# A change to a kernel

A Trainium2 kernel in Tile. Each change is traced through the code before it is run; then its result is given, and at the end why.

## The inputs

From the reference program:

~~~python
D_MODEL = 1024
BATCH = 1
SEQ = 256
DEPTH = 2
N_A_LAYERS = DEPTH // 2
N_B_LAYERS = DEPTH - N_A_LAYERS
S5_GROUP = 16
S5_GROUPS = D_MODEL // S5_GROUP
S5_STATE = 64
DT_MIN = 1e-3
DT_MAX = 1e-1
N_HEADS = 16
HEAD_DIM = D_MODEL // N_HEADS
Q_BLOCK = 128
N_EXPERT_GROUPS = 4
EXPERTS_PER_GROUP = 8
N_EXPERTS = N_EXPERT_GROUPS * EXPERTS_PER_GROUP
TOP_K = 2
D_EXPERT = D_MODEL // 4
EPS = 1e-6
NEG = -1e30
kernel_name = "yoco_s5_fox_hier_moe_adaln"
~~~

The reference program's inputs, by name, type and shape:

~~~text
x: float32 [1, 256, 1024]
c: float32 [1, 1024]
ln_g: float32 [2, 2, 1024]
ada_w: float32 [2, 2, 1024, 3072]
ada_b: float32 [2, 2, 3072]
s5_w_in: float32 [1, 1024, 1024]
s5_lambda_re: float32 [1, 64, 64]
s5_lambda_im: float32 [1, 64, 64]
s5_log_dt: float32 [1, 64]
s5_b_re: float32 [1, 64, 64, 16]
s5_b_im: float32 [1, 64, 64, 16]
s5_c_re: float32 [1, 64, 16, 64]
s5_c_im: float32 [1, 64, 16, 64]
s5_d: float32 [1, 1024]
s5_w_out: float32 [1, 1024, 2048]
kv_g: float32 [1024]
kv_ada_w: float32 [1024, 2048]
kv_ada_b: float32 [2048]
kv_w: float32 [1024, 2064]
kv_fb: float32 [16]
k_norm_g: float32 [64]
fox_w_qg: float32 [1, 1024, 2048]
fox_q_norm_g: float32 [1, 64]
fox_w_o: float32 [1, 1024, 1024]
moe_wg: float32 [2, 1024, 4]
moe_bg: float32 [2, 4]
moe_we: float32 [2, 1024, 32]
moe_be: float32 [2, 32]
moe_w1: float32 [2, 32, 1024, 256]
moe_w3: float32 [2, 32, 1024, 256]
moe_w2: float32 [2, 32, 256, 1024]
~~~

## The kernel

This version passes the check below. Parts that the changes do not touch are left out, as marked.

~~~python
import math
from contextlib import ExitStack
from types import SimpleNamespace
import concourse.bass as bass
import concourse.tile as tile
from concourse import mybir
from concourse._compat import with_exitstack
from concourse.masks import make_identity
F32 = mybir.dt.float32
F32R = mybir.dt.float32r
BF = mybir.dt.bfloat16
I32 = mybir.dt.int32
AF = mybir.ActivationFunctionType
OP = mybir.AluOpType
AX = mybir.AxisListType.X
PSUM = bass.MemoryType.PSUM
D = 1024
T = 256
KD = 8
NE = 32
CAP = 32
NQ = NE // 4
EPS = 1e-6
BIG = 1e30
MAGIC = 12582912.0
LN2_HI = 0.693145751953125
LN2_LO = 1.4286067653e-06
C_C, C_LNG, C_KVG, C_ADAB, C_FB = 0, 8, 40, 48, 136
C_KG, C_QG = 137, 138
C_RB, C_LRE, C_LIM, C_LDT, C_GB, C_S5D, C_N = 140, 212, 244, 276, 308, 340, 356
@with_exitstack
def trunk(ctx: ExitStack, tc: tile.TileContext, A, out, ring=10, ring2=4, ring3=5, ring4=3, ring5=4, lpb=2, TK=2):
    nc = tc.nc
    V, S, G, PE = nc.vector, nc.scalar, nc.gpsimd, nc.tensor
    ENGINES = {e.engine for e in (V, S, G, PE)}
    const = ctx.enter_context(tc.tile_pool(name="const", bufs=1))
    small = ctx.enter_context(tc.tile_pool(name="small", bufs=2))
    wpool = ctx.enter_context(tc.tile_pool(name="ring", bufs=ring))
    slots = [wpool] * ring
    turn_ = [0]
    psum = ctx.enter_context(tc.tile_pool(name="psum", bufs=1, space=PSUM))
    def acc_tile():
        return psum.tile([128, 512], F32, tag="acc", name="acc", bufs=4)
    def mm_tile():
        return psum.tile([128, 512], F32, tag="mm", name="mm", bufs=4)
    ahead, later = [], []
    def new_slot():
        turn_[0] = (turn_[0] + 1) % len(slots)
        return slots[turn_[0]].tile([128, 2048], F32, tag="w", name="w")
    def fetch(src):
        t = new_slot()
        nc.sync.dma_start(t, src)
        return t
    def block(name, *idx):
        for i, (b, t) in enumerate(ahead):
            if b == (name, idx):
                del ahead[i]
                return t
        if (name, idx) in later:
            later.remove((name, idx))
        return fetch(A[name][idx])
    def prefetch(name, *idx):
        ahead.append(((name, idx), fetch(A[name][idx])))
    def set_slots(*pools):
        at = sorted(((j + 0.5) / n, i) for i, (_, n) in enumerate(pools) for j in range(n))
        slots[:] = [pools[i][0] for _, i in at]
    def grow(es, name, n, side="left"):
        pool = es.enter_context(tc.tile_pool(name=name, bufs=n, side=side))
        extra.append((pool, n))
        set_slots((wpool, ring), *extra)
    extra = []
    def shrink():
        extra.clear()
        set_slots((wpool, ring))
    cols = const.tile([128, C_N], F32, name="cols")
    nc.scalar.dma_start(cols, A["cols"])
    h = const.tile([128, 2, D], F32, name="h")
    nc.scalar.dma_start(h, A["x"].rearrange("(i p) d -> p i d", p=128))
    smallw = const.tile([128, KD, 88], F32, name="smallw")
    ident = const.tile([128, 128], F32, name="ident")
    make_identity(nc, ident)
    tri = const.tile([128, 128], F32, name="tri")
    trib = const.tile([128, 128], BF, name="trib")
    onesb = const.tile([128, 128], BF, name="onesb")
    V.memset(onesb, 1.0)
    ones = const.tile([128, 128], F32, name="ones")
    V.memset(ones, 1.0)
    slot = const.tile([128, CAP], F32, name="slot")
    G.iota(slot, pattern=[[1, CAP]], base=1, channel_multiplier=0, allow_small_or_imprecise_dtypes=True)
    desc = const.tile([128, NE], F32, name="desc")
    G.iota(desc, pattern=[[-1, NE]], base=NE, channel_multiplier=0, allow_small_or_imprecise_dtypes=True)
    nhalf = const.tile([128, 16], F32, name="nhalf")
    V.memset(nhalf, -0.5)
    hpi = const.tile([128, 1], F32, name="hpi")
    V.memset(hpi, math.pi / 2)
    sc = const.tile([128, KD], F32, name="sc")
    S.activation(sc, cols[:, C_C:C_C + KD], AF.Silu)
    sc32 = const.tile([128, KD, 32], F32, name="sc32")
    V.tensor_copy(sc32, sc[:, :, None].to_broadcast([128, KD, 32]))
    diag = const.tile([128, 32], F32, name="diag")
    for q in range(4):
        r = slice(32 * q, 32 * q + 32)
        G.tensor_copy(diag[r, :], ident[r, r])
    def bands(w):
        return w.rearrange("p (k q i) -> p q k i", q=4, i=32)
    def as_columns(ps, n, dst, bias):
        t = small.tile([128, 512], F32, tag="rows", name="bandsum", bufs=1)
        v = t[:, 0:32 * n].rearrange("p (k i) -> p k i", i=32)
        V.tensor_tensor(v, ps[:, 0:32 * n].rearrange("p (k i) -> p k i", i=32),
                        diag[:, None, :].to_broadcast([128, n, 32]), op=OP.mult)
        V.tensor_reduce(dst, v, axis=AX, op=OP.add)
        V.tensor_tensor(dst, dst, bias, op=OP.add)
    def ada_cols(name, bias, lng, sh, g):
        ps = mm_tile()
        for k in range(KD):
            w = bands(block(name, k))
            for q in range(4):
                PE.matmul(ps[32 * q:32 * q + 32, :], sc32[:, k, :], w[:, q], start=k == 0, stop=k == KD - 1)
            if k < KD - 1:
                yield
        m = small.tile([128, 16], F32, tag="mod", name="mod")
        as_columns(ps, 16, m, cols[:, bias:bias + 16])
        V.tensor_copy(sh, m[:, 0:8])
        V.scalar_tensor_tensor(g, m[:, 8:16], 1.0, cols[:, lng:lng + 8], op0=OP.add, op1=OP.mult)
        yield
    pick = const.tile([128, 2, 128], F32, name="pick")
# ... lines 127 to 129 left out
    def ada_cols_pe(name, j, put):
        ps = mm_tile()
        for b, w in enumerate([block(name, j, b) for b in range(4)]):
            for kk in range(2):
                for q in range(4):
                    PE.matmul(ps[32 * q:32 * q + 32, 0:256], sc32[:, 2 * b + kk, :],
                              bands(w[:, 1024 * kk:1024 * kk + 1024])[:, q],
                              start=b + kk == 0, stop=b == 3 and kk == 1)
        put(ps)
        yield
    def ada_gate_pe(name, j, li, gbc, at_once=False):
        ps = mm_tile() if at_once else acc_tile()
        rows = small.tile([128, 512], F32, tag="rows", name="rows", bufs=1)
        G.memset(rows, 0.0)
        for n in range(2):
            nc.scalar.dma_start(rows[32 * n:32 * n + 1, :], A["gbias"][li, n:n + 1, :])
        for b, w in enumerate([block(name, j, b) for b in range(4)]):
            for q in range(4):
                PE.matmul(ps[32 * q:32 * q + 32, :], sc32[:, 2 * b + q // 2, :], w[:, 512 * q:512 * q + 512],
                          start=b == 0, stop=b == 3)
            if not at_once:
                yield
        ins = V.tensor_tensor(rows, ps, rows, op=OP.add)
        if not at_once:
            tc.keep_in_program_order(ins)
        yield
        for n in range(2):
            pt = mm_tile()
            PE.matmul(pt, pick[:, n, :], rows, start=True, stop=True)
            S.activation(gbc[:, 512 * n:512 * n + 512], pt, AF.Copy)
    def silu_row(pool):
        o = pool.tile([128, D], F32, name="scr")
        for n in range(2):
            pt = mm_tile()
            for k in range(4):
                PE.matmul(pt[:, 128 * k:128 * k + 128], sc[:, 4 * n + k:4 * n + k + 1].to_broadcast([128, 128]), ident,
                          start=True, stop=True)
            S.activation(o[:, 512 * n:512 * n + 512], pt, AF.Copy)
        return o
    def ada_cols_v(name, j, sc_row, dst, bias, lng=None):
        for b in range(4):
            w = block(name, j, b)
            for c in range(2):
                wc = w[:, 1024 * c:1024 * c + 1024]
                V.tensor_tensor_reduce(wc, wc, sc_row, 1.0, 0.0, op0=OP.mult, op1=OP.add,
                                       accum_out=dst[:, 2 * b + c:2 * b + c + 1])
                yield
        V.tensor_tensor(dst, dst, cols[:, bias:bias + 8], op=OP.add)
        if lng is not None:
            V.scalar_tensor_tensor(dst, dst, 1.0, cols[:, lng:lng + 8], op0=OP.add, op1=OP.mult)
    def as_shift(bias, sh):
        return lambda ps: as_columns(ps, 8, sh, cols[:, bias:bias + 8])
    def as_gain(bias, lng, g):
        def put(ps):
            as_columns(ps, 8, g, cols[:, bias + 8:bias + 16])
            V.scalar_tensor_tensor(g, g, 1.0, cols[:, lng:lng + 8], op0=OP.add, op1=OP.mult)
        return put
    def run(g, n=99):
        for _ in range(n):
            if next(g, 0) == 0:
                return
    def mod_tiles(name):
        return (const.tile([128, KD], F32, name="sh" + name), const.tile([128, KD], F32, name="g" + name))
    def gate_tile(pool):
        return pool.tile([128, D], F32, tag="gbc", name="gbc", bufs=1)
    def new_ssq():
        return small.tile([128, 2, 2], F32, tag="ssq", name="ssq")
    def square(ssq, i, n):
        S.activation(mm_tile(), h[:, i, 512 * n:512 * n + 512], AF.Square, accum_out=ssq[:, i, n:n + 1])
    def rms(ssq, xs, i):
        ms = small.tile([128, 1], F32, tag="ms", name="ms")
        V.tensor_scalar(ms, ssq[:, i, 0:1], 1.0 / D, EPS, op0=OP.mult, op1=OP.add)
        V.scalar_tensor_tensor(ms, ssq[:, i, 1:2], 1.0 / D, ms, op0=OP.mult, op1=OP.add)
        rstd = small.tile([128, 1], F32, tag="rstd", name="rstd")
        G.tensor_tensor(rstd, ms, nhalf[:, 0:1], op=OP.pow)
        V.tensor_scalar(xs[:, i, :], h[:, i, :], rstd, None, op0=OP.mult)
    def across(xs, kk, pt):
        for k2 in range(2):
            k = 2 * kk + k2
            for i in range(2):
                PE.transpose(pt[:, 256 * k2 + 128 * i:256 * k2 + 128 * i + 128],
                             xs[:, i, 128 * k:128 * k + 128], ident)
        return pt
    def modulate(xs, sh, g, dst, done=None):
        for kk in range(4):
            pt = done[kk] if done else across(xs, kk, mm_tile())
            o = dst(kk)
            for k2 in range(2):
                k = 2 * kk + k2
                src = pt[:, 256 * k2:256 * k2 + 256]
                if k2 % 2:
                    V.tensor_scalar(o[:, k2, :], src, g[:, k:k + 1], sh[:, k:k + 1], op0=OP.mult, op1=OP.add)
                else:
                    S.activation(o[:, k2, :], src, AF.Identity, bias=sh[:, k:k + 1], scale=g[:, k:k + 1])
    def add(src, i, n):
        s = slice(512 * n, 512 * n + 512)
        V.tensor_tensor(h[:, i, s], src, h[:, i, s], op=OP.add)
    def add_gated(src, gbc, i, n, pool, tag="res", bufs=2):
        t = pool.tile([128, 512], F32, tag=tag, name=tag, bufs=bufs)
        V.tensor_tensor(t, src, gbc[:, 512 * n:512 * n + 512], op=OP.mult)
        add(t, i, n)
    def exp_parts(pool, x, shape, both=True):
        def t(n):
            return pool.tile(shape, F32, tag="ex" + n, name="ex" + n, bufs=1)
        n, f, p, e = t("n"), t("f"), t("p"), t("e")
        ei = pool.tile(shape, I32, tag="exi", name="exi", bufs=1)
        V.tensor_scalar(n, x, 1.0 / math.log(2.0), MAGIC, op0=OP.mult, op1=OP.add)
        V.tensor_scalar(n, n, -MAGIC, -126.0, op0=OP.add, op1=OP.max)
        V.tensor_scalar(n, n, 127.0, None, op0=OP.min)
# ... lines 239 to 244 left out
        V.tensor_scalar(e, n, 127.0, 8388608.0, op0=OP.add, op1=OP.mult)
        V.tensor_copy(ei, e)
        two = ei.bitcast(F32)
        V.tensor_tensor(p, p, two, op=OP.mult)
        return p, two
    def router(l, sh, g):
        sw = smallw[:, :, 16 + 36 * l:52 + 36 * l]
        c36 = small.tile([128, 36], F32, tag="c36", name="c36", bufs=1)
        t = small.tile([128, 512], F32, tag="rows", name="wsh", bufs=1)[:, :36 * KD].rearrange("p (k e) -> p k e", e=36)
        V.tensor_tensor(t, sw, sh[:, :, None].to_broadcast([128, KD, 36]), op=OP.mult)
        V.tensor_reduce(c36, t.rearrange("p k e -> p e k"), axis=AX, op=OP.add)
        pc = mm_tile()
        PE.matmul(pc[:, :36], ones, c36, start=True, stop=True)
        V.tensor_tensor(c36, pc[:, :36], cols[:, C_RB + 36 * l:C_RB + 36 * l + 36], op=OP.add)
        V.tensor_tensor(sw, sw, g[:, :, None].to_broadcast([128, KD, 36]), op=OP.mult)
        return c36
    orders = [[(n, (l, q, j)) for q in range(NQ) for n, m in (("wa", 8), ("wb", 4)) for j in range(m)]
              for l in range(2)]
    def load(l):
        while orders[l] and len(ahead) < len(slots) - 1:
            n, i = orders[l].pop(0)
            prefetch(n, *i)
    def moe(l, sh, g, gbc, c36, slots_):
        es = ExitStack()
        if slots_:
            grow(es, f"ring2{l}", slots_)
        ma = es.enter_context(tc.tile_pool(name=f"moe{l}", bufs=1))
        def rows_tile(n):
            return ma.tile([128, KD, 128], F32, tag="xg", name=n, bufs=3)
        hTs = [rows_tile("hT") for _ in range(2)]
        sw = smallw[:, :, 16 + 36 * l:52 + 36 * l]
        mb = []
        rstd = ma.tile([128, 2], F32, name="rstds")
        def across(i, n):
            pt = mm_tile()
            for k4 in range(4):
                k = 4 * n + k4
                PE.transpose(pt[:, 128 * k4:128 * k4 + 128], h[:, i, 128 * k:128 * k + 128], ident)
            o = hTs[i][:, 4 * n:4 * n + 4, :]
            src = pt.rearrange("p (k t) -> p k t", k=4)
            if i:
                V.tensor_copy(o, src)
            else:
                S.activation(o, src, AF.Copy)
        def norm(ssq):
            ms = small.tile([128, 2], F32, tag="ms2", name="ms2")
            V.tensor_scalar(ms, ssq[:, :, 0], 1.0 / D, EPS, op0=OP.mult, op1=OP.add)
            V.scalar_tensor_tensor(ms, ssq[:, :, 1], 1.0 / D, ms, op0=OP.mult, op1=OP.add)
            G.tensor_tensor(rstd, ms, nhalf[:, 0:2], op=OP.pow)
        def t2(n, w):
            return ma.tile([128, 2, w], F32, name=n)
# ... lines 296 to 299 left out
        selb = ma.tile([128, 2, NE], BF, name="selb")
        pls = []
        def logits(i, n):
            if not pls:
                pls.append(acc_tile())
            for k in range(4 * n, 4 * n + 4):
                PE.matmul(pls[0][:, 64 * i:64 * i + 36], hTs[i][:, k, :], sw[:, k],
                          start=k == 0 and i == 0, stop=k == KD - 1, skip_group_check=True)
        def route_tile(pl, i):
            V.scalar_tensor_tensor(lg[:, i], pl[:, 64 * i:64 * i + 36], rstd[:, i:i + 1], c36, op0=OP.mult, op1=OP.add)
            yield
            gl = lg[:, i, 0:4]
            def rank_first(x, w, mx):
                V.tensor_reduce(mx[:, i], x, axis=AX, op=OP.max)
                yield
                V.scalar_tensor_tensor(cand[:, i, 0:w], x, mx[:, i], desc[:, NE - w:], op0=OP.is_equal, op1=OP.mult)
                yield
                V.tensor_reduce(top[:, i], cand[:, i, 0:w], axis=AX, op=OP.max)
                yield
# ... lines 319 to 335 left out
        def weigh():
            V.tensor_tensor(ge, lg[:, :, 0:4], gm.to_broadcast([128, 2, 4]), op=OP.subtract)
            V.tensor_tensor(e2, m2, m1, op=OP.subtract)
            S.activation(ge, ge, AF.Exp)
            S.activation(e2, e2, AF.Exp)
            pr = mm_tile()
            PE.matmul(pr[:, 0:32], trib, selb[:, 0, :], start=True, stop=True)
            PE.matmul(pr[:, 32:64], onesb, selb[:, 0, :], start=True, stop=False)
            PE.matmul(pr[:, 32:64], trib, selb[:, 1, :], start=False, stop=True)
            PE.matmul(pr[:, 64:96], onesb, selb[:, 0, :], start=True, stop=False)
            PE.matmul(pr[:, 64:96], onesb, selb[:, 1, :], start=False, stop=True)
            V.scalar_tensor_tensor(rk.rearrange("p i e -> p (i e)"), pr[:, 0:64], 1.0,
                                   selb.rearrange("p i e -> p (i e)"), op0=OP.add, op1=OP.mult)
            most = ma.tile([128, 1], F32, name="most")
            mosti = ma.tile([128, 1], I32, name="mosti")
# ... lines 351 to 353 left out
        def gate_values():
            V.tensor_reduce(gs, ge, axis=AX, op=OP.add)
            V.scalar_tensor_tensor(r1, e2, 1.0, gs, op0=OP.add, op1=OP.mult)
            V.reciprocal(w1, r1)
            V.tensor_tensor(e2, e2, w1, op=OP.mult)
            for i in range(2):
                V.tensor_scalar(gates[:, i], o1[:, i], w1[:, i], None, op0=OP.mult)
                V.scalar_tensor_tensor(gates[:, i], o2[:, i], e2[:, i], gates[:, i], op0=OP.mult, op1=OP.add)
        scs, xgs, Ps, acc = {}, {}, {}, []
        shp = [128, 4, CAP]
        def place(q):
            P = mb[0].tile([128, 2, 4, CAP], F32, tag="P", name="P", bufs=2)
            Pr = mb[0].tile([128, 2, 4, CAP], F32, tag="Pr", name="Pr", bufs=1)
            e = slice(4 * q, 4 * q + 4)
            for i in range(2):
                V.tensor_tensor(P[:, i], slot[:, None, :].to_broadcast(shp), rk[:, i, e, None].to_broadcast(shp),
                                op=OP.is_equal)
                V.tensor_scalar(Pr[:, i], P[:, i], rstd[:, i:i + 1], None, op0=OP.mult)
            Ps[q] = P, Pr
        def gather(q):
            Pr = Ps[q][1]
            xg = xgs[q] = rows_tile("xg")
            for n in range(2):
                px = mm_tile()
                for c4 in range(4):
                    c = 4 * n + c4
                    for i in range(2):
                        PE.matmul(px[:, 128 * c4:128 * c4 + 128], h[:, i, 128 * c:128 * c + 128],
                                  Pr[:, i].rearrange("p a b -> p (a b)"), start=i == 0, stop=i == 1)
                for c4 in range(4):
                    c = 4 * n + c4
                    src = px[:, 128 * c4:128 * c4 + 128]
                    if c4 % 2:
                        V.tensor_scalar(xg[:, c], src, g[:, c:c + 1], sh[:, c:c + 1], op0=OP.mult, op1=OP.add)
                    else:
                        S.activation(xg[:, c], src, AF.Identity, bias=sh[:, c:c + 1], scale=g[:, c:c + 1])
        def spread(q):
            P = Ps.pop(q)[0]
            e = slice(4 * q, 4 * q + 4)
            pS = mm_tile()
            for i in range(2):
                V.tensor_tensor(P[:, i], P[:, i], gates[:, i, e, None].to_broadcast(shp), op=OP.mult)
                PE.transpose(pS[:, 128 * i:128 * i + 128], P[:, i].rearrange("p a b -> p (a b)"), ident)
            Sc = scs[q] = mb[0].tile([128, T], F32, tag="Sc", name="Sc", bufs=2)
            V.tensor_copy(Sc, pS[:, :T])
        def turned(a):
            pa = mm_tile()
            for f in range(2):
                PE.transpose(pa[:, 128 * f:128 * f + 128], a[:, 128 * f:128 * f + 128], ident)
            aT = mb[0].tile([128, 256], F32, tag="aT", name="aT", bufs=2)
            V.tensor_copy(aT, pa[:, 0:256])
            return aT
        def first(q, between):
            xg = xgs.pop(q)
            ph = mm_tile()
            for k in range(KD):
                w = block("wa", l, q, k)
                for s in range(4):
                    PE.matmul(ph[32 * s:32 * s + 32, :], xg[:, k, 32 * s:32 * s + 32],
                              w[:, 512 * s:512 * s + 512], start=k == 0, stop=k == KD - 1)
                if k in between:
                    between[k]()
            a = mb[0].tile([128, 256], F32, tag="a", name="a", bufs=2)
            S.activation(a, ph[:, 0:256], AF.Silu)
            V.tensor_tensor(a, a, ph[:, 256:512], op=OP.mult)
            return a
        def second(q, aT, y, n):
            py = mm_tile()
            for f in range(2):
                w = block("wb", l, q, 2 * n + f)
                for s in range(4):
                    PE.matmul(py[32 * s:32 * s + 32, :], aT[:, 128 * f + 32 * s:128 * f + 32 * s + 32],
                              w[:, 512 * s:512 * s + 512], start=f == 0, stop=f == 1)
            c = slice(512 * n, 512 * n + 512)
            V.tensor_tensor(y[:, c], py, gbc[:, c], op=OP.mult)
        def scatter(q, y, n, done=None):
            for i in range(2):
                PE.matmul(acc[i][n], scs[q][:, 128 * i:128 * i + 128], y[:, 512 * n:512 * n + 512],
                          start=q == 0, stop=q == NQ - 1, skip_group_check=True)
                if done:
                    done(i, n, acc[i][n])
        def overflow(rv):
            with tc.If(rv > CAP):
                gov = t2("gov", NE)
                V.tensor_scalar(gov, rk, float(CAP) + 0.5, None, op0=OP.is_gt)
                V.tensor_tensor(gov, gov, gates, op=OP.mult)
                hnT = [rows_tile("hnT") for _ in range(2)]
                for i in range(2):
                    x = mb[0].tile([128, D], F32, tag="y", name="xn", bufs=2)
                    V.tensor_scalar(x, h[:, i], rstd[:, i:i + 1], None, op0=OP.mult)
                    for kk in range(2):
                        pt = mm_tile()
                        for k4 in range(4):
                            k = 4 * kk + k4
                            o = pt[:, 128 * k4:128 * k4 + 128]
                            PE.transpose(o, x[:, 128 * k:128 * k + 128], ident)
                            V.tensor_scalar(hnT[i][:, k, :], o, g[:, k:k + 1], sh[:, k:k + 1],
                                            op0=OP.mult, op1=OP.add)
                with tc.For_i(0, NQ, 1) as q:
                    gcol = t2("gcol", 4)
                    nc.sync.dma_start(gcol, gov.rearrange("p i (q s) -> p i q s", s=4)[:, :, bass.ds(q, 1), :]
                                      .rearrange("p i o s -> p i (o s)"))
                    for s in range(4):
                        c = slice(512 * s, 512 * s + 512)
                        def part(name, j):
                            w = mb[0].tile([128, 2, 512], F32, tag="y", name="ow", bufs=2)
                            nc.sync.dma_start(w, A[name][l, bass.ds(q, 1), 2 * j:2 * j + 2, :, c]
                                              .rearrange("o k p n -> p (o k) n"))
                            return w
                        ph = [mm_tile() for _ in range(2)]
                        for kp in range(4):
                            w = part("wa", kp)
                            for i in range(2):
                                for kk in range(2):
                                    PE.matmul(ph[i], hnT[i][:, 2 * kp + kk, :], w[:, kk],
                                              start=kp + kk == 0, stop=kp == 3 and kk == 1)
                        aTs = []
                        for i in range(2):
                            a = mb[0].tile([128, 256], F32, tag="a", name="oa", bufs=2)
                            S.activation(a, ph[i][:, 0:256], AF.Silu)
                            V.scalar_tensor_tensor(a, a, gcol[:, i, s:s + 1], ph[i][:, 256:512],
                                                   op0=OP.mult, op1=OP.mult)
                            aTs.append(turned(a))
                        for n in range(2):
                            w = part("wb", n)
                            py = [mm_tile() for _ in range(2)]
                            for f in range(2):
                                for i in range(2):
                                    PE.matmul(py[i], aTs[i][:, 128 * f:128 * f + 128], w[:, f],
                                              start=f == 0, stop=f == 1)
                            for i in range(2):
                                add_gated(py[i], gbc, i, n, mb[0], "y", 2)
        def start(gated, ssq, fill, after):
            with tc.manual_schedule(engines=ENGINES):
                steps = [gated(i) for i in range(2)]
                for st in steps:
                    next(st)
                for i, st in enumerate(steps):
                    next(st)
                    across(i, 1)
                    square(ssq, i, 1)
                    logits(i, 1)
                after()
                mb.append(es.enter_context(tc.tile_pool(name=f"moeb{l}", bufs=1, side="right")))
                norm(ssq)
                step(fill, 4)
                for _ in zip(*[route_tile(pls[0], i) for i in range(2)]):
                    pass
                mosti = weigh()
                place(0)
                gather(0)
                gate_values()
            load(l)
            return mosti
        def experts(mosti, fill, done, tail=()):
            y = None
            for q in range(NQ):
                last = q == NQ - 1
                work = {}
                if last:
                    scatter(q - 1, y, 1)
                    overflow(nc.values_load(mosti[0:1, 0:1], min_val=0, max_val=T))
                elif q:
                    work[1] = lambda y=y: scatter(q - 1, y, 1)
                a = first(q, work)
                if q == 0:
                    step(fill, 99)
                    acc[:] = [[acc_tile() for _ in range(2)] for _ in range(2)]
                if not last:
                    place(q + 1)
                    gather(q + 1)
                spread(q)
                aT = turned(a)
                y = mb[0].tile([128, D], F32, tag="y", name="y", bufs=2)
                second(q, aT, y, 0)
                if last:
                    scatter(q, y, 0, done)
                second(q, aT, y, 1)
                if last:
                    scatter(q, y, 1, done)
                else:
# ... lines 535 to 547 left out
    def step(work, n=1):
        for _ in range(n):
            while work and next(work[0], 0) == 0:
                work.pop(0)
    t32 = [128, 32]
    uy = ExitStack()
    yp = uy.enter_context(tc.tile_pool(name="uy", bufs=1, side="right"))
    gb00 = gate_tile(yp)
    uT = yp.tile([128, 8, T], F32, name="uT")
    s5 = ExitStack()
    sp = s5.enter_context(tc.tile_pool(name="s5", bufs=1))
    hnT = sp.tile([128, KD, T], F32, name="hnT")
    braw = sp.tile([128, 2, 32, 32], F32, name="braw")
    craw = sp.tile([128, 2, 32, 32], F32, name="craw")
    hp = ExitStack()
    hpool = hp.enter_context(tc.tile_pool(name="hn0", bufs=1))
# ... lines 564 to 567 left out
    jmp = hpool.tile([128, 128], F32, name="jmp")
    G.iota(jmp, pattern=[[1, 128]], base=0, channel_multiplier=-1, allow_small_or_imprecise_dtypes=True)
    def st(n):
        return sp.tile(t32, F32, name=n)
# ... lines 572 to 574 left out
    def turn(x):
        V.tensor_scalar(rnd, x, MAGIC, -MAGIC, op0=OP.add, op1=OP.add)
        V.tensor_tensor(x, x, rnd, op=OP.subtract)
    TWO_PI = 2 * math.pi * (1 - 1e-7)
    p, two = exp_parts(sp, ldt, t32)
    V.tensor_tensor(dt, p, two, op=OP.add)
    V.tensor_tensor(th, lim, dt, op=OP.mult)
    V.tensor_scalar(th, th, 1.0 / (2 * math.pi), None, op0=OP.mult)
    turn(th)
    V.tensor_scalar(th2, th, 2.0, None, op0=OP.mult)
    turn(th2)
    V.tensor_scalar(tE, th, 128.0, None, op0=OP.mult)
    turn(tE)
    cosT = sp.tile([128, 32, 64], F32, name="cosT")
    sinT = sp.tile([128, 32, 64], F32, name="sinT")
    tix = sp.tile([128, 64], F32, name="tix")
# ... lines 591 to 598 left out
    V.tensor_tensor(z, lre, dt, op=OP.mult)
    p, two = exp_parts(sp, z, t32)
    V.tensor_tensor(mag, p, two, op=OP.add)
    V.scalar_tensor_tensor(em1, two, -1.0, p, op0=OP.add, op1=OP.add)
    V.tensor_tensor(mag2, mag, mag, op=OP.mult)
# ... lines 604 to 616 left out
    xs = hpool.tile([128, 2, D], F32, name="xs")
# ... lines 618 to 620 left out
    are, aim = st("are"), st("aim")
    kre = sp.tile([128, 2, 32], F32, name="kre")
    kim = sp.tile([128, 2, 32], F32, name="kim")
    Ere, Eim = st("Ere"), st("Eim")
    V.tensor_tensor(hs, hs, hs, op=OP.mult)
    V.tensor_tensor(hE, hE, hE, op=OP.mult)
    V.tensor_scalar(am1, hs, -2.0, 1.0, op0=OP.mult, op1=OP.add)
    V.tensor_tensor(are, am1, mag, op=OP.mult)
    V.tensor_tensor(am1, am1, em1, op=OP.mult)
    V.scalar_tensor_tensor(am1, hs, -2.0, am1, op0=OP.mult, op1=OP.add)
    V.tensor_tensor(aim, mag, sin1, op=OP.mult)
    V.tensor_scalar(hE, hE, -2.0, 1.0, op0=OP.mult, op1=OP.add)
    V.tensor_tensor(Ere, hE, mag2, op=OP.mult)
    V.tensor_tensor(Eim, sE, mag2, op=OP.mult)
    V.tensor_tensor(den, lre, lre, op=OP.mult)
    V.tensor_tensor(tmp, lim, lim, op=OP.mult)
    V.tensor_tensor(den, den, tmp, op=OP.add)
    V.reciprocal(den, den)
    V.tensor_tensor(cre, am1, lre, op=OP.mult)
    V.tensor_tensor(tmp, aim, lim, op=OP.mult)
    V.tensor_tensor(cre, cre, tmp, op=OP.add)
    V.tensor_tensor(cre, cre, den, op=OP.mult)
    V.tensor_tensor(cim, aim, lre, op=OP.mult)
    V.tensor_tensor(tmp, am1, lim, op=OP.mult)
    V.tensor_tensor(cim, cim, tmp, op=OP.subtract)
    V.tensor_tensor(cim, cim, den, op=OP.mult)
# ... lines 647 to 652 left out
    half = sp.tile([128, 2], F32, name="half")
# ... lines 654 to 656 left out
    keep = sp.tile([128, 2, 64], F32, name="keep")
    V.memset(keep, 1.0)
    V.memset(keep[:, :, 0:1], 0.0)
    V.tensor_scalar(tri, jmp, 0.0, None, op0=OP.is_ge)
    V.tensor_scalar(trib, jmp, 0.0, None, op0=OP.is_gt)
# ... lines 662 to 668 left out
    modulate(xs, sh00, g00, lambda kk: hnT[:, 2 * kk:2 * kk + 2, :], turned_xs)
    def drive_u(m, ps):
        if m not in wu and m // 2 not in wu:
            wu[m // 2] = block("win", m // 2)
        w = wu[m // 2].rearrange("p (k c) -> p k c", k=8)
        for k in range(KD):
            for hh in range(2):
                for v in range(2):
                    c0 = 128 * (m % 2) + 64 * hh
                    PE.matmul(ps[64 * v:64 * v + 64, 128 * hh:128 * hh + 128], w[:, k, c0:c0 + 64], hnT[:, k, v::2],
                              start=k == 0 and hh == 0, stop=k == KD - 1, skip_group_check=True)
        S.activation(uT[:, m, :], ps[:, :T], AF.Copy)
# ... lines 681 to 683 left out
    lp = s5.enter_context(tc.tile_pool(name="s5loop", bufs=1))
# ... lines 685 to 691 left out
    kds = [sp.tile([128, 2, 2, 64], F32, name=f"kd{j}") for j in range(2)]
# ... lines 693 to 698 left out
    def prepare_b(m):
        p4 = slice(4 * m, 4 * m + 4)
        ab = lp.tile([128, 2, 2, 2, 2, 32], F32, tag="ab", name="ab", bufs=1)
        t1 = lp.tile([128, 2, 4, 32], F32, tag="abt", name="abt", bufs=1)
        t2 = lp.tile([128, 2, 4, 32], F32, tag="abu", name="abu", bufs=1)
# ... lines 704 to 707 left out
        def halves(x):
            return x.rearrange("p (h q) c -> p h (q c)", h=2)
        def at(ri, v):
            return ab[:, ri, :, v].rearrange("p h q c -> p h (q c)")
# ... lines 712 to 716 left out
    def flip_b(m):
        pt = mm_tile()
        ab = bzs[m]
        for hh in range(2):
            for ri in range(2):
                o = 256 * hh + 128 * ri
                PE.transpose(pt[:, o:o + 128], ab[:, ri, hh].rearrange("p v q c -> p (v q c)"), ident)
        bz = bzs[m] = lp.tile([128, 2, 2, 2, 128], F32, tag="bz", name="bz", bufs=1)
        for pr in range(2):
            S.activation(bz[:, pr].rearrange("p v r s -> p (v r s)"), pt, AF.Copy, scale=half[:, pr:pr + 1])
    def prepare_c(m):
        p4 = slice(4 * m, 4 * m + 4)
        cz = lp.tile([128, 3, 2, 4, 32], F32, tag="cz", name="cz", bufs=2)
        t1 = lp.tile([128, 2, 2, 4, 32], F32, tag="ct1", name="ct1", bufs=1)
        t2 = lp.tile([128, 2, 2, 4, 32], F32, tag="ct2", name="ct2", bufs=1)
# ... lines 732 to 746 left out
    def direct(m, pk):
        cz, _ = czs[m]
        for q in range(4):
            o = slice(32 * (q % 2), 32 * (q % 2) + 32)
            for ri in range(2):
                PE.matmul(pk[o, 32 * (q // 2):32 * (q // 2) + 32], braw[:, ri, 4 * m + q, :], cz[:, ri, 0, q, :],
                          start=ri == 0, stop=ri == 1)
    def direct_d(m, pk):
        kd = czs[m][1]
        for q in range(2):
            r = slice(32 * q, 32 * q + 32)
            V.tensor_tensor(kd[r, :, 0, r], pk[r, 0:64].rearrange("p (h c) -> p h c", h=2), kd[r, :, 0, r], op=OP.add)
    def drive(m):
        m1 = lp.tile([128, 2, 2, 4, 64], F32, tag="m1", name="m1", bufs=lpb)
        m2 = lp.tile([128, 2, 2, 4, 64], F32, tag="m2", name="m2", bufs=lpb)
# ... lines 762 to 776 left out
    def scan(m, hf):
        m1, m2 = ms_[m][:2]
        if not hf:
            rt = lp.tile([128, 2, 4, 64], F32, tag="rt", name="rt", bufs=1)
# ... lines 781 to 786 left out
        if not hf:
            p4 = slice(4 * m, 4 * m + 4)
            carry = lp.tile([128, 2, 4], F32, tag="carry", name="carry", bufs=2)
            c2 = lp.tile([128, 2, 4], F32, tag="c2", name="c2", bufs=2)
# ... lines 791 to 797 left out
    def turn_back(m):
        m1, m2, _ = ms_[m]
        p4 = slice(4 * m, 4 * m + 4)
        for dst, tab in ((m1, cosT), (m2, sinT)):
            V.tensor_tensor(dst.rearrange("p h r a j -> p (h r) a j"), m2.rearrange("p h r a j -> p (h r) a j"),
                            tab[:, None, p4, :].to_broadcast([128, 4, 4, 64]), op=OP.mult)
# ... lines 804 to 822 left out
    def value(m):
        if m % 2 == 0:
            wval[m // 2] = block("woutv", m // 2)
        for t in range(2):
            for n in range(2):
                c0 = 1024 * (m % 2) + 512 * n
                PE.matmul(val[t][n], uT[:, m, 128 * t:128 * t + 128], wval[m // 2][:, c0:c0 + 512],
                          start=m == 0, stop=m == 7)
# ... lines 831 to 859 left out
    M = moe(0, sh01, g01, gb01, router(0, sh01, g01), ring2)
    step(side, 99)
    gp = uy.enter_context(tc.tile_pool(name="gate", bufs=1, side="right"))
    vg = gp.tile([128, 2, D], F32, name="vg")
    uH, uL = (gp.tile([128, KD, T], F32R, name=n) for n in ("uH", "uL"))
# ... lines 865 to 868 left out
    def split_u(m):
        S.activation(uH[:, m], uT[:, m], AF.Copy)
        V.tensor_tensor(uL[:, m], uT[:, m], uH[:, m].bitcast(F32), op=OP.subtract)
    def split_w(w):
        o = gp.tile([128, 2, 512], F32R, tag="ws", name="ws", bufs=3)
        S.activation(o[:, 0], w, AF.Copy)
        V.tensor_tensor(o[:, 1], w, o[:, 0].bitcast(F32), op=OP.subtract)
        return o
    def gated(pg, i, n):
        sg = gp.tile([128, 512], F32, tag="sg", name="sg", bufs=2)
        S.activation(sg, pg, AF.Sigmoid)
        yield
        V.tensor_tensor(sg, sg, vg[:, i, 512 * n:512 * n + 512], op=OP.mult)
        add(sg, i, n)
        yield
# ... lines 884 to 910 left out
    def after():
        uy.close()
        grow(more, "ring3", ring3, "right")
    mosti = M.start(lambda i: gated(pg[i], i, 1), ssq, fill, after)
    ssq2 = new_ssq()
    def add_square(i, n, src):
        add(src, i, n)
        square(ssq2, i, n)
# ... lines 919 to 923 left out
    ap = es.enter_context(tc.tile_pool(name="heads", bufs=1))
    e2 = ExitStack()
    tp = e2.enter_context(tc.tile_pool(name="fox", bufs=1, side="right"))
    ev = ExitStack()
    vp = ev.enter_context(tc.tile_pool(name="values", bufs=1, side="right"))
# ... lines 929 to 934 left out
    VP = [9, 9, 4, 3]
# ... lines 936 to 940 left out
    def quarters(b):
        return (0, 2, 1, 3) if b == ("wo", 3) else range(4)
    def split_next():
# ... lines 944 to 953 left out
        o = tp.tile([128, 2, 512], F32R, tag="ws", name="ws", bufs=3)
# ... lines 955 to 957 left out
    def quarter():
        while len(ready) < 3 and (todo or rest_blocks or rest):
            split_next()
        turns[0] += 1
        if turns[0] % VP[turns[0] // 20 % 4] == 0:
            step(vwork)
        return ready.pop(0)
    between = []
    def tick(n=1):
        for _ in range(n):
            while between and next(between[0], 0) == 0:
                between.pop(0)
    def hn_parts(xs, sh, g, also=None):
        o = tp.tile([128, KD, 2, T], F32R, tag="hn", name="hn", bufs=1)
# ... lines 972 to 976 left out
        for kk in range(4):
            xf = tp.tile([128, 2, T], F32, tag="xf", name="xf", bufs=2)
# ... lines 979 to 991 left out
    xs = tp.tile([128, 2, D], F32, tag="xs", name="xs", bufs=1)
# ... lines 993 to 997 left out
    kn = ap.tile([128, 2, 16, 66], F32, name="kn")
    qn = ap.tile([128, 2, 16, 66], F32, name="qn")
    v = vp.tile([128, 2, D], F32, name="v")
    G.memset(kn[:, :, :, 65:66], 1.0)
    G.memset(qn[:, :, :, 64:65], 1.0)
    pz = acc_tile()
    def forget_logits(kk, x):
        for k2 in range(2):
            k = 2 * kk + k2
            PE.matmul(pz[:16, :T], smallw[:, k, 0:16], x[:, k2, :], start=k == 0, stop=k == KD - 1)
    hk = hn_parts(xs, shkv, gkv, forget_logits)
    def project(src, n, use):
        pk = [acc_tile() for _ in range(2)]
        for k in range(KD):
            w = quarter()
            for a, b in ((0, 0), (1, 0), (0, 1)):
                for i in range(2):
                    PE.matmul(pk[i], src[:, k, a, 128 * i:128 * i + 128], w[:, b],
                              start=k + a + b == 0, stop=k == KD - 1 and b == 1)
            tick()
        between.append(use(n, pk))
    gqk = tp.tile([128, 1], F32, name="gqk")
    V.tensor_tensor(gqk, cols[:, C_KG:C_KG + 1], cols[:, C_QG:C_QG + 1], op=OP.mult)
    V.tensor_scalar(gqk[0:64], gqk[0:64], 1.0 / 8, None, op0=OP.mult)
    def head_norm(dst):
        def use(n, pk):
            ss = [ap.tile([128, 8], F32, tag="ss", name="ss", bufs=2) for _ in range(2)]
            rs = [ap.tile([128, 8], F32, tag="rs", name="rs", bufs=2) for _ in range(2)]
            sqs = []
            for i in range(2):
                sq = tp.tile([128, 512], F32, tag="xf", name="sq", bufs=2)
# ... lines 1029 to 1042 left out
    def use_v(n, pk):
        for i in range(2):
            S.activation(v[:, i, 512 * n:512 * n + 512], pk[i], AF.Copy)
        yield
    def forget_gates():
        zT = ap.tile([16, T], F32, name="zT")
# ... lines 1049 to 1053 left out
        def a32(n):
            return ap.tile(t32, F32, name="f_" + n)
# ... lines 1056 to 1058 left out
        V.tensor_tensor(fa, fa, fz, op=OP.min)
# ... lines 1060 to 1062 left out
        V.tensor_tensor(fe, p, two, op=OP.add)
        V.tensor_scalar(fs, fe, 2.0, None, op0=OP.add)
        V.reciprocal(fs, fs)
        V.tensor_tensor(fs, fs, fe, op=OP.mult)
        V.tensor_tensor(f2, fs, fs, op=OP.mult)
# ... lines 1068 to 1071 left out
        V.scalar_tensor_tensor(fp, fp, 1.0, fs, op0=OP.add, op1=OP.mult)
        V.tensor_scalar(fz, fz, 0.0, None, op0=OP.min)
# ... lines 1074 to 1081 left out
    mask = vp.tile([128, 2, 128], F32, name="mask")
# ... lines 1083 to 1086 left out
    def turned_heads(hg):
        ts = hts[hg] = []
        for src, nm in ((kn, "kA"), (qn, "qA")):
            dst = ap.tile([66, 4, T], F32, tag=nm, name=nm, bufs=1)
# ... lines 1091 to 1104 left out
    def weights(hg):
        kA, qA = hts.pop(hg)
        prs = hps[hg] = []
        for qt in range(2):
            w = 128 * (qt + 1)
            pr = vp.tile([128, 4, w], F32, tag=f"pr{qt}", name="pr", bufs=1)
            prs.append(pr)
            mx = small.tile([128, 4], F32, tag="mx", name="mx")
            sm = small.tile([128, 4], F32, tag="sm", name="sm")
# ... lines 1114 to 1131 left out
    def turned_weights(hg):
# ... lines 1133 to 1136 left out
        pT = vp.tile([128, 4, 3, 128], F32, tag="pT", name="pT", bufs=2)
# ... lines 1138 to 1152 left out
    def ahead_of_moe():
        while todo:
            b = todo.pop(0)
            rest_blocks.append(b)
            prefetch(*b)
        while later:
            n, i = later.pop(0)
            prefetch(n, *i)
        while gate_blocks:
            prefetch(*gate_blocks.pop(0))
        load(1)
    def release():
        es.close()
        grow(er, "ring4", ring4)
        ahead_of_moe()
        return
        yield
    def both(*gs):
        gs = list(gs)
        while gs:
            for g in list(gs):
                if next(g, 0) == 0:
                    gs.remove(g)
                else:
                    yield
# ... lines 1178 to 1206 left out
        V.tensor_scalar(o, o, 1.0, 0.5, op0=OP.add, op1=OP.mult)
        V.tensor_tensor(o, po.rearrange("p (a t) -> p a t", a=2), o, op=OP.mult)
    def split_values(hg):
        o = sgT[:, 2 * hg:2 * hg + 2, :]
        hi, lo = oT[:, 2 * hg:2 * hg + 2, 0, :], oT[:, 2 * hg:2 * hg + 2, 1, :]
        S.activation(hi, o, AF.Copy)
        V.tensor_tensor(lo, o, hi.bitcast(F32), op=OP.subtract)
    def out_proj(hg):
        for c in quarters(("wo", hg)):
            w = quarter()
            m, n = 2 * hg + c // 2, c % 2
            for i in range(2):
                for a, b in ((0, 0), (1, 0), (0, 1)):
                    PE.matmul(wacc[i][n], oT[:, m, a, 128 * i:128 * i + 128], w[:, b],
                              start=m + a + b == 0, stop=m == 7 and b == 1)
            if hg < 3:
                tick(1 + c % 2)
# ... lines 1224 to 1233 left out
    sgT = tp.tile([128, 8, T], F32, tag="xs", name="sgT", bufs=1)
# ... lines 1235 to 1250 left out
    oT = tp.tile([128, KD, 2, T], F32R, tag="hn", name="oT", bufs=1)
# ... lines 1252 to 1271 left out
    M = moe(1, sh11, g11, gb11, c36, 0)
# ... lines 1273 to 1277 left out
    def added(i):
        yield
        add(wacc[i][1], i, 1)
        yield
    mosti = M.start(added, ssq, fill, lambda: None)
    def add_out(i, n, src):
        add(src, i, n)
        c = slice(512 * n, 512 * n + 512)
        nc.sync.dma_start(out[0, 128 * i:128 * i + 128, c], h[:, i, c])
    M.experts(mosti, fill, add_out)
    er.close()
def layouts(x, c, ln_g, ada_w, ada_b, s5_w_in, s5_lambda_re, s5_lambda_im, s5_log_dt, s5_b_re, s5_b_im,
# ... lines 1290 to 1293 left out
    def col(a):
        return np.asarray(a).reshape(-1, 128).T
# ... lines 1296 to 1305 left out
    cols[:, C_S5D:C_S5D + 16] = np.tile(np.asarray(s5_d[0]).reshape(16, 64).T, (2, 1))
# ... lines 1307 to 1310 left out
    def pairs(a):
        return np.asarray(a).reshape(32, 2, 64).transpose(1, 2, 0).reshape(128, 32)
# ... lines 1313 to 1327 left out
    def by_state(re, im):
        o = np.zeros((2, 64, 2, 32, 2, 16), f)
        for ri, a in enumerate((re, im)):
            a = np.asarray(a).reshape(32, 2, 64, 16)
            for s in range(2):
                o[s, :, ri, :, s] = a[:, s].transpose(1, 0, 2)
        return o.reshape(128, 2, 32, 32)
    s5b = by_state(s5_b_re[0], s5_b_im[0])
    s5c = by_state(np.asarray(s5_c_re[0]).transpose(0, 2, 1), np.asarray(s5_c_im[0]).transpose(0, 2, 1))
    def rows(w, per):
        k, n = w.shape
        return w.reshape(k // 128 // per, per, 128, n).transpose(0, 2, 1, 3).reshape(-1, 128, per * n)
    def chunks(w):
        n = w.shape[1] // 512
        return w.reshape(2, 4, 128, n, 512).transpose(3, 0, 2, 1, 4).reshape(n, 2, 128, 2048)
    def bands(w):
        n = w.shape[1] // 256
        return w.reshape(8, 128, n, 256).transpose(2, 1, 0, 3).reshape(n, 128, 2048)
    d = {"x": np.asarray(x)[0], "cols": cols, "smallw": smallw, "s5b": s5b, "s5c": s5c}
    def over(w):
        return w.T.reshape(4, 2, 128, D).transpose(0, 2, 1, 3).reshape(4, 128, 2 * D)
    def sets(w, turned=()):
        return np.stack([over(w[:, D * j:D * j + D]) if j in turned else rows(w[:, D * j:D * j + D], 2)
                         for j in range(w.shape[1] // D)])
# ... lines 1352 to 1362 left out
    w13 = np.concatenate([np.asarray(moe_w1), np.asarray(moe_w3)], axis=-1)
    d["wa"] = w13.reshape(2, NQ, 4, KD, 128, 512).transpose(0, 1, 3, 4, 2, 5).reshape(2, NQ, KD, 128, 2048)
    d["wb"] = (np.asarray(moe_w2).reshape(2, NQ, 4, 2, 128, 2, 512).transpose(0, 1, 5, 3, 4, 2, 6)
               .reshape(2, NQ, 4, 128, 2048))
    return {n: np.ascontiguousarray(a) for n, a in d.items()}
def kernel(**inputs):
    import concourse.bacc as bacc
    from concourse.bass_utils import run_bass_kernel_spmd
    arrays = layouts(**inputs)
    nc = bacc.Bacc("TRN2", target_bir_lowering=False, num_devices=1)
    A = {n: nc.dram_tensor(n, a.shape, mybir.dt.from_np(a.dtype), kind="ExternalInput").ap()
         for n, a in arrays.items()}
    out = nc.dram_tensor("out_0_dram", (1, T, D), F32, kind="ExternalOutput").ap()
    with tile.TileContext(nc, schedule_with_timeline_sim=True) as tc:
        trunk(tc, A, out)
    r = run_bass_kernel_spmd(nc, [arrays], core_ids=[0])
    return r.results[0]["out_0_dram"]
~~~

## The check

Each version is built for the chip and then run in the instruction-level simulator with its race detector on. The run must end, and the outputs must be finite and agree with the reference within bounds. A version can fail by a data race, a semaphore race, a deadlock, NaN or inf, wrong values, a read of memory that it has not written, or a refusal by the build. The simulator fills memory that was never written with NaN and refuses most reads of bytes that still belong to an earlier tile. Tile gives a tile its slot at its first write; tiles of one tag take their slots in the order in which the code first writes them, while other ready work may be reordered; a deadlock over slots is found when the kernel is built.

## Change 1, to the kernel above

~~~diff
--- before.py
+++ after.py
@@ -29,7 +29,7 @@
 C_KG, C_QG = 137, 138
 C_RB, C_LRE, C_LIM, C_LDT, C_GB, C_S5D, C_N = 140, 212, 244, 276, 308, 340, 356
 @with_exitstack
-def trunk(ctx: ExitStack, tc: tile.TileContext, A, out, ring=10, ring2=4, ring3=5, ring4=3, ring5=4, lpb=2, TK=2):
+def trunk(ctx: ExitStack, tc: tile.TileContext, A, out, ring=12, ring2=4, ring3=5, ring4=3, ring5=4, lpb=2, TK=2):
     nc = tc.nc
     V, S, G, PE = nc.vector, nc.scalar, nc.gpsimd, nc.tensor
     ENGINES = {e.engine for e in (V, S, G, PE)}
@@ -95,8 +95,8 @@
     V.memset(hpi, math.pi / 2)
     sc = const.tile([128, KD], F32, name="sc")
     S.activation(sc, cols[:, C_C:C_C + KD], AF.Silu)
-    sc32 = const.tile([128, KD, 32], F32, name="sc32")
-    V.tensor_copy(sc32, sc[:, :, None].to_broadcast([128, KD, 32]))
+    def sc32(k):
+        return sc[:, k:k + 1].to_broadcast([128, 32])
     diag = const.tile([128, 32], F32, name="diag")
     for q in range(4):
         r = slice(32 * q, 32 * q + 32)
@@ -115,7 +115,7 @@
         for k in range(KD):
             w = bands(block(name, k))
             for q in range(4):
-                PE.matmul(ps[32 * q:32 * q + 32, :], sc32[:, k, :], w[:, q], start=k == 0, stop=k == KD - 1)
+                PE.matmul(ps[32 * q:32 * q + 32, :], sc32(k), w[:, q], start=k == 0, stop=k == KD - 1)
             if k < KD - 1:
                 yield
         m = small.tile([128, 16], F32, tag="mod", name="mod")
@@ -132,7 +132,7 @@
         for b, w in enumerate([block(name, j, b) for b in range(4)]):
             for kk in range(2):
                 for q in range(4):
-                    PE.matmul(ps[32 * q:32 * q + 32, 0:256], sc32[:, 2 * b + kk, :],
+                    PE.matmul(ps[32 * q:32 * q + 32, 0:256], sc32(2 * b + kk),
                               bands(w[:, 1024 * kk:1024 * kk + 1024])[:, q],
                               start=b + kk == 0, stop=b == 3 and kk == 1)
         put(ps)
@@ -145,7 +145,7 @@
             nc.scalar.dma_start(rows[32 * n:32 * n + 1, :], A["gbias"][li, n:n + 1, :])
         for b, w in enumerate([block(name, j, b) for b in range(4)]):
             for q in range(4):
-                PE.matmul(ps[32 * q:32 * q + 32, :], sc32[:, 2 * b + q // 2, :], w[:, 512 * q:512 * q + 512],
+                PE.matmul(ps[32 * q:32 * q + 32, :], sc32(2 * b + q // 2), w[:, 512 * q:512 * q + 512],
                           start=b == 0, stop=b == 3)
             if not at_once:
                 yield
@@ -270,7 +270,7 @@
             grow(es, f"ring2{l}", slots_)
         ma = es.enter_context(tc.tile_pool(name=f"moe{l}", bufs=1))
         def rows_tile(n):
-            return ma.tile([128, KD, 128], F32, tag="xg", name=n, bufs=3)
+            return ma.tile([128, KD, 128], F32, tag="xg", name=n, bufs=2)
         hTs = [rows_tile("hT") for _ in range(2)]
         sw = smallw[:, :, 16 + 36 * l:52 + 36 * l]
         mb = []
@@ -362,7 +362,7 @@
         scs, xgs, Ps, acc = {}, {}, {}, []
         shp = [128, 4, CAP]
         def place(q):
-            P = mb[0].tile([128, 2, 4, CAP], F32, tag="P", name="P", bufs=2)
+            P = mb[0].tile([128, 2, 4, CAP], F32, tag="P", name="P", bufs=1)
             Pr = mb[0].tile([128, 2, 4, CAP], F32, tag="Pr", name="Pr", bufs=1)
             e = slice(4 * q, 4 * q + 4)
             for i in range(2):
@@ -437,16 +437,16 @@
                 gov = t2("gov", NE)
                 V.tensor_scalar(gov, rk, float(CAP) + 0.5, None, op0=OP.is_gt)
                 V.tensor_tensor(gov, gov, gates, op=OP.mult)
-                hnT = [rows_tile("hnT") for _ in range(2)]
+                hnT = [mb[0].tile([128, KD, 128], F32, tag="y", name="hnT", bufs=2) for _ in range(2)]
                 for i in range(2):
-                    x = mb[0].tile([128, D], F32, tag="y", name="xn", bufs=2)
-                    V.tensor_scalar(x, h[:, i], rstd[:, i:i + 1], None, op0=OP.mult)
+                    x = mb[0].tile([128, 256], F32, tag="aT", name="dr", bufs=2)[:, 0:128]
+                    V.tensor_scalar(x, ident, rstd[:, i:i + 1], None, op0=OP.mult)
                     for kk in range(2):
                         pt = mm_tile()
                         for k4 in range(4):
                             k = 4 * kk + k4
                             o = pt[:, 128 * k4:128 * k4 + 128]
-                            PE.transpose(o, x[:, 128 * k:128 * k + 128], ident)
+                            PE.matmul(o, h[:, i, 128 * k:128 * k + 128], x, start=True, stop=True)
                             V.tensor_scalar(hnT[i][:, k, :], o, g[:, k:k + 1], sh[:, k:k + 1],
                                             op0=OP.mult, op1=OP.add)
                 with tc.For_i(0, NQ, 1) as q:
@@ -456,7 +456,7 @@
                     for s in range(4):
                         c = slice(512 * s, 512 * s + 512)
                         def part(name, j):
-                            w = mb[0].tile([128, 2, 512], F32, tag="y", name="ow", bufs=2)
+                            w = new_slot()[:, 0:1024].rearrange("p (k n) -> p k n", k=2)
                             nc.sync.dma_start(w, A[name][l, bass.ds(q, 1), 2 * j:2 * j + 2, :, c]
                                               .rearrange("o k p n -> p (o k) n"))
                             return w
@@ -482,7 +482,13 @@
                                     PE.matmul(py[i], aTs[i][:, 128 * f:128 * f + 128], w[:, f],
                                               start=f == 0, stop=f == 1)
                             for i in range(2):
-                                add_gated(py[i], gbc, i, n, mb[0], "y", 2)
+                                for c2 in range(2):
+                                    r = slice(256 * c2, 256 * c2 + 256)
+                                    t = mb[0].tile([128, 256], F32, tag="aT", name="ot", bufs=2)
+                                    V.tensor_tensor(t, py[i][:, r], gbc[:, 512 * n + 256 * c2:512 * n + 256 * c2 + 256],
+                                                    op=OP.mult)
+                                    PE.matmul(acc[i][n][:, r], ident, t, start=False, stop=False,
+                                              skip_group_check=True)
         def start(gated, ssq, fill, after):
             with tc.manual_schedule(engines=ENGINES):
                 steps = [gated(i) for i in range(2)]
@@ -510,7 +516,7 @@
             for q in range(NQ):
                 last = q == NQ - 1
                 work = {}
-                if last:
+                if q == NQ // 2:
                     scatter(q - 1, y, 1)
                     overflow(nc.values_load(mosti[0:1, 0:1], min_val=0, max_val=T))
                 elif q:
@@ -519,10 +525,10 @@
                 if q == 0:
                     step(fill, 99)
                     acc[:] = [[acc_tile() for _ in range(2)] for _ in range(2)]
+                spread(q)
                 if not last:
                     place(q + 1)
                     gather(q + 1)
-                spread(q)
                 aT = turned(a)
                 y = mb[0].tile([128, D], F32, tag="y", name="y", bufs=2)
                 second(q, aT, y, 0)
@@ -1369,7 +1375,7 @@
     import concourse.bacc as bacc
     from concourse.bass_utils import run_bass_kernel_spmd
     arrays = layouts(**inputs)
-    nc = bacc.Bacc("TRN2", target_bir_lowering=False, num_devices=1)
+    nc = bacc.Bacc("TRN2", target_bir_lowering=False, num_devices=1, dynamic_dma_scratch_size=1024)
     A = {n: nc.dram_tensor(n, a.shape, mybir.dt.from_np(a.dtype), kind="ExternalInput").ap()
          for n, a in arrays.items()}
     out = nc.dram_tensor("out_0_dram", (1, T, D), F32, kind="ExternalOutput").ap()
~~~

### Trace

1. The hunks, in order.
- `ring` 10→12: pool `ring`, tag `w`, two more `[128, 2048]` F32 slots.
- `sc32` tile becomes a broadcast view of `sc`, the stationary operand in `ada_cols`, `ada_cols_pe` and `ada_gate_pe`.
- Tag `xg`: bufs 3→2.
- Tag `P`: bufs 2→1.
- `overflow`: `hnT` moves to tag `y`; `x` becomes a diagonal under tag `aT`; the transpose becomes a matmul; `part` uses `new_slot()`; results go into `acc[i][n]` through an `ident` matmul.
- `overflow` moves from q=7 to q=4.
- `spread(q)` moves before `place(q + 1)`.
- `dynamic_dma_scratch_size=1024`.

2. SBUF, per partition.
- Added: 2×8192 = 16384 B.
- Freed at every point: `sc32` 8×32×4 = 1024 B, and the scratch, 16384−1024 = 15360 B. The Trainium skill, "SBUF — State Buffer", gives the carveout as 16 KiB.
- The net is 0 B. Each MoE phase also frees 4096 B (`xg`) and 1024 B (`P`).
- The scratch holds the SWDGE rings. Every printed `dma_start` is on `nc.sync` or `nc.scalar`. The left-out lines may hold others and are not guessed at.

3. Is `sc32(k)` a legal operand? It is SBUF, F32, `[128, 32]`, with step 0 on the free dim. `S.activation(sc, ...)` writes it first. Dim 0 still steps one row, and every column holds `sc[:, k]`, the values the old copy held. `silu_row` feeds a step-0 view of `sc` as the stationary operand to PE, so the builder has a lowering for that form. Only the width differs, 32 against 128, and the output `ps[32q:32q+32]` matches 32.

4. Do two `xg` slots suffice?
- `hTs[0]` and `hTs[1]` take both. Their last readers are `logits(i, 1)`, before `gather(0)` in `start`, so `xg0` gets a freed slot.
- At q=0, `first(0)` reads `xg0` and `gather(1)` takes the second slot.
- At q=4, `xg4` is live across `overflow`, which no longer allocates this tag.
- At q=6, `gather(7)` follows `first(6)`. At most two are live.

5. Does one `P` slot suffice? `place(0)` writes `P0`, and `spread(0)` scales and transposes it before `place(1)`. The release depends only on earlier lines. `gates` comes from `gate_values()` in `start`. With `Sc` at bufs 2, `Sc3` is last read by `scatter(3, y, 1)`, and `Sc5` is written at q=5, well after that.

6. Main loop at the edges. At q=4, `scatter(3, y, 1)` runs directly and `work` stays empty. At q=7, `elif q` now sets `work[1]`, so `scatter(6, y, 1)` runs at k=1 of `first(7)`, ahead of `scatter(7, ...)` with `stop`. Each scatter still runs once. The non-last branch of `experts` is left out.

7. Tags `y`, `aT` and `a` inside the block.
- `y3` has its last read before `overflow`, so both `y` slots are free for `hnT[0]` and `hnT[1]`, each 8×128×4 = 4096 B, equal to `[128, D]`. No other `y` tile is made inside now.
- `aT3` was read in `second(3, ...)`. The two `dr` tiles finish before the loop.
- In the loop, `aTs[0]` and `aTs[1]` take both `aT` slots.
- Then n=0, i=0, c2=0 makes `t` with `tag="aT", bufs=2`, a third tile.
- Is a slot free? `aTs[i]` is read by `PE.matmul(py[i], aTs[i][:, 128 * f:...], w[:, f])` at n=0 and again at n=1. Neither slot is released until the n=1 matmuls for that i have run.

8. Can the n=1 matmuls run before the n=0 `t` is written?
- They need the `wb` n=1 weights in a `w` slot and two new `mm` tiles. Tag `mm` has 4 slots.
- `ph[0]` and `ph[1]` are released after the Silu and the multiply. The two `pa` tiles are released after the copy into `aT`.
- `py` for n=0 holds 2 slots until the `t` writes read them. `py` for n=1 takes the other 2.
- `overflow` is not under `manual_schedule`, and ready work of another tag may be reordered.
- No `mm` or `w` tile is written between the two `py` pairs in code order, apart from the n=1 `w`.
- So PE can issue the n=1 matmuls ahead of the waiting `ident` matmuls. `aTs[0]` is released after f=1, i=0, and the four `t` tiles of n=0 and four of n=1 then cycle through the two slots.
- The `mm` count is exactly 4 of 4, provided no outer `mm` tile is live across the `If`. At the top of q=4, the `px`, `pS`, `pa` and `py` tiles of q=3 all have their readers earlier. The cycle from step 7 opens.

9. Is a `w` slot free inside the block?
- `load` stops at `len(ahead) < len(slots) - 1`, so one slot is spare in total.
- `new_slot()` goes round `slots` by turn, whatever each pool holds.
- The slot list has N entries and at most N−1 consecutive turns are live, so the next turn's pool has a free slot. The turn after it may not.
- Inside the block there are 4×6 = 24 allocations, which pass over every pool: `ring` with 12, plus extras of 4 or 5, or 3.
- Prefetched tiles in `ahead` are read only after the `If`, and the block is scheduled as one unit. A pool full of them can never serve an inner tile.
- Example for layer 1, if the slots are 12+3 = 15: 14 live turns leave one position free. If that position is a `ring` position, `ring4` holds 3 of 3, and 24 turns reach `ring4`.
- With two pools and one spare slot, one pool is always full.
- This holds if `load` has refilled `ahead` at the end of q=3. Blocks remain: 96 in total, 48 used. The refill call would lie in the left-out tail of `experts`, so it is not confirmed. The only printed calls are in `start` and `ahead_of_moe`. If those were all, `ahead` would be empty by q=2.
- The deadlock is therefore conditional on unseen lines. A DMA left outside the block cannot move past it usefully either, since `w` tiles of a pool are first written in code order.

10. Turn shift after the block. The 24 turns move `turn_`, so later prefetches may wait for a pool's slot. Each such slot is freed by the last read of an earlier-fetched block, which gives a stall and no cycle.

11. Values in the block.
- `matmul(o, h[:, i, chunk], x)` gives `h.T @ diag(rstd)`, the old result. Four `start=True` matmuls share a bank, but nothing accumulates among them.
- The `acc` matmuls have `start=False`. Per the Trainium skill, "PSUM — Partial Sum Buffer", they add where the bit is set. `scatter(0, ...)` set all 512 columns, and each `acc` tile has its own bank.
- With 512 picks over 32 experts the mean is 16 against `CAP` 32, so the branch may not even run.

12. Weighing. No race, unwritten read or wrong value follows from the printed lines. Two slot hazards exist, both met at build. The first is the round-robin `new_slot()` inside the `If` meeting a pool full of prefetched blocks, which is certain if `ahead` is refilled, a line left out. The second is the third `aT` tile of step 7, whose cycle step 8 opens only by reordering, with `mm` at 4 of 4. Together they make a slot deadlock at build the likeliest outcome. A pass needs both to clear.

Verdict before the run: it deadlocks (chance of passing: 30 in 100).

### Result

The version passed the check. It also gave the right result on a Trainium2 chip.

## Why change 1 passed

A near version deadlocked:

~~~text
DeadlockException: Deadlock detected!
Tile P_3207 (needed by I-3209, InstTensorTensor from kernel.py::369) is waiting for a slot of tag 'P' (without tag= or offset=, a tile's tag is its name) of pool 'moeb0' (bufs=1); all of that tag's slots are held by P_2723.
Tile xn_2814 (needed by I-2808, BassTileConditionalBlock from kernel.py::436) is waiting for a slot of tag 'xg' of pool 'moe0' (bufs=2); only 1 of that tag's slots is held (by xg_2729), but this control-flow block can't start until as many are free as its body uses.
If the tiles on a line above must be live at the same time, raise bufs= for their tag or give some of them another tag.
[cut]
~~~

From that version to this one (the hunks that bear on the fault; one other is left out):

~~~diff
--- before.py
+++ after.py
@@ -440,6 +440,6 @@
                 hnT = [mb[0].tile([128, KD, 128], F32, tag="y", name="hnT", bufs=2) for _ in range(2)]
                 for i in range(2):
-                    x = rows_tile("xn").rearrange("p k n -> p (k n)")
-                    V.tensor_scalar(x, h[:, i], rstd[:, i:i + 1], None, op0=OP.mult)
+                    x = mb[0].tile([128, 256], F32, tag="aT", name="dr", bufs=2)[:, 0:128]
+                    V.tensor_scalar(x, ident, rstd[:, i:i + 1], None, op0=OP.mult)
                     for kk in range(2):
                         pt = mm_tile()
@@ -447,5 +447,5 @@
                             k = 4 * kk + k4
                             o = pt[:, 128 * k4:128 * k4 + 128]
-                            PE.transpose(o, x[:, 128 * k:128 * k + 128], ident)
+                            PE.matmul(o, h[:, i, 128 * k:128 * k + 128], x, start=True, stop=True)
                             V.tensor_scalar(hnT[i][:, k, :], o, g[:, k:k + 1], sh[:, k:k + 1],
                                             op0=OP.mult, op1=OP.add)
@@ -483,7 +483,11 @@
                                               start=f == 0, stop=f == 1)
                             for i in range(2):
-                                t = rows_tile("ot")[:, 0:4, :].rearrange("p k n -> p (k n)")
-                                V.tensor_tensor(t, py[i], gbc[:, 512 * n:512 * n + 512], op=OP.mult)
-                                PE.matmul(acc[i][n], ident, t, start=False, stop=False, skip_group_check=True)
+                                for c2 in range(2):
+                                    r = slice(256 * c2, 256 * c2 + 256)
+                                    t = mb[0].tile([128, 256], F32, tag="aT", name="ot", bufs=2)
+                                    V.tensor_tensor(t, py[i][:, r], gbc[:, 512 * n + 256 * c2:512 * n + 256 * c2 + 256],
+                                                    op=OP.mult)
+                                    PE.matmul(acc[i][n][:, r], ident, t, start=False, stop=False,
+                                              skip_group_check=True)
         def start(gated, ssq, fill, after):
             with tc.manual_schedule(engines=ENGINES):
~~~

The weakest place is the `tc.If` block, now at `q == NQ // 2`. The deciding rule comes from the message, not a skill page: a control-flow block cannot start until as many slots of a tag are free as its body uses for tiles made inside it.

At q=4, `gather(4)` has already filled one of the two `xg` slots, and only `first(4)`, after the block, frees it. The near version took `xn` and `ot` from `rows_tile` inside the block. With one slot held by `xg_2729`, likely the tile of `gather(4)`, the block never started. The `P` line is likely a consequence: `P_2723` is released by `spread(4)`, also after the block. `bufs=1` on `P` stands here too and holds because the block starts.

Here `x` and `t` use `tag="aT"`, whose last outer tile was read in `second(3, ...)`. `hnT` uses `y`, which is free after `scatter(q - 1, y, 1)`. A 1024 B `aT` tile cannot hold a `[128, D]` row, hence the diagonal with a matmul and the two halves of `t`. The kernel before the change had `xg` at `bufs=3`: one slot live at q=7, two free for `hnT`.

No run shows `rv > CAP`, so the values inside the branch may be not run, on the chip included.

The trace in hindsight. Step 4 closed the real risk: "`xg4` is live across `overflow`, which no longer allocates this tag."

Step 9 built a deadlock on a condition, "if `load` has refilled `ahead` at the end of q=3", and step 12 let it decide the forecast. The refill was assumed. The only printed calls are in `start` and `ahead_of_moe`, each group consumes 12 blocks, and `block` falls back to `fetch`, so the printed code needs no refill. Step 9 itself noted that `ahead` "would be empty by q=2". That left no printed line supporting a full pool. The build shows no such deadlock; an empty `ahead` is the likely reason.

Step 8 opened the third-`aT` cycle with `mm` at 4 of 4, and step 12 still counted it as a hazard. The passing version has those lines and builds. The byte counts of the steps recount correctly. Step 9's list of extras is loose: the printed `grow` appends to `extra`, so layer 0 may hold the 4 of `ring2` and the 5 of `ring3` together.

To carry over. When a `tc.If` block moves into the middle of a pipelined loop or a tag's `bufs` shrinks, list each tag the body allocates and count the outer tiles of that tag that are written before the block and read after it. A hazard that needs an unprinted call should not decide the forecast.
